# A change to a kernel

A Trainium2 kernel in raw Bass. Each change is traced through the code before it is run; then its result is given, and at the end why.

## The inputs

From the reference program:

~~~python
D_MODEL = 1024
BATCH = 1
SEQ = 256
DEPTH = 1
CHUNK = 64
N_MIXERS = 3
PLE_DIM = 256
D_FF = 4 * D_MODEL
NORM_EPS = 1e-6
SSM_GROUP = 16
SSM_GROUPS = D_MODEL // SSM_GROUP
SSM_STATE = 64
DT_MIN = 1e-3
DT_MAX = 1e-1
CONV_WIDTH = 3
FOX_HEAD_DIM = 64
FOX_HEADS = D_MODEL // FOX_HEAD_DIM
Q_BLOCK = 128
N_SSM_LAYERS = len(range(0, DEPTH, N_MIXERS))
N_CONV_LAYERS = len(range(1, DEPTH, N_MIXERS))
N_FOX_LAYERS = len(range(2, DEPTH, N_MIXERS))
DEPTH_2 = 2
GRID_W = 64
CTX_LEN = 256
HEAD_DIM = 64
BRANCH_WIDTH = D_MODEL // 2
FOURIER_GROUP_DIM = 64
FOURIER_GROUPS = BRANCH_WIDTH // FOURIER_GROUP_DIM
CONV_WIDTH_2 = BRANCH_WIDTH
CONV_KERNEL = 31
GQA_Q_HEADS = BRANCH_WIDTH // HEAD_DIM
GQA_GROUP = 4
GQA_KV_HEADS = GQA_Q_HEADS // GQA_GROUP
DIFF_QK_DIM = HEAD_DIM
DIFF_V_DIM = 2 * HEAD_DIM
DIFF_HEADS = BRANCH_WIDTH // DIFF_V_DIM
N_BRANCH = 4
FFN_HIDDEN = -(-8 * D_MODEL // (3 * 256)) * 256
ROPE_BASE = 10000.0
AXIS_ROT_DIM = HEAD_DIM // 2
EPS = 1e-6
def setup_inputs(seed=0):
    out = dict(first_inputs(seed))
    for name, value in second_inputs(seed + 1).items():
        if name != "x":
            out[name + "_2"] = value
    return out
def setup_inputs(seed=0):
    import zlib
    import numpy as np
    out = dict(_drawn_inputs(seed))
    spreads = {}
    factors = {'norm_ple': 8.0,
     'ssm_lam_re': 8.0,
     'ssm_lam_im': 2.874,
     'ssm_log_dt': 2.889,
     'ssm_b_re': 3.976,
     'ssm_b_im': 3.963,
     'ssm_c_re': 4.088,
     'ssm_c_im': 3.996,
     'norm_mix_2': 8.0,
     'conv_b_2': 8.0,
     'conv_ln_g_2': 8.0,
     'conv_ln_b_2': 8.0,
     'q_norm_2': 8.0,
     'k_norm_2': 8.0,
     'lam_q1_2': 4.267,
     'lam_k1_2': 3.067,
     'lam_q2_2': 3.862,
     'lam_k2_2': 5.504,
     'diff_norm_2': 8.0,
     'norm_ffn_2': 6.947,
     'final_norm_2': 2.908}
    for name, (base, spread) in spreads.items():
        noise = np.random.default_rng([zlib.crc32(name.encode()), seed]).standard_normal(out[name].shape)
        drawn = base * np.exp(spread * noise) if base else spread * noise
        out[name] = __import__('jax').numpy.asarray(drawn.astype(out[name].dtype))
    for name, factor in factors.items():
        out[name] = (out[name] * factor).astype(out[name].dtype)
    return out
~~~

## The kernel

This version passes the check below. Parts that the changes do not touch are left out, as marked.

~~~python
from contextlib import ExitStack
import numpy as np
import concourse.bass as bass
from concourse import mybir
F32 = mybir.dt.float32
F32R = mybir.dt.float32r
I32 = mybir.dt.int32
ALU = mybir.AluOpType
ACT = mybir.ActivationFunctionType
AX_X = mybir.AxisListType.X
P = 128
D = 1024
KD = D // P
SEQ = 256
# ... lines 15 to 75 left out
def build(nc, A, out, spill):
    ctx = ExitStack()
    with ctx:
# ... lines 79 to 91 left out
        def sem(name):
            return ctx.enter_context(nc.semaphore(name))
# ... lines 94 to 111 left out
        gb = ctx.enter_context(nc.psum_tensor("gb", [P, 4, 512], F32))
# ... lines 113 to 272 left out
        s_ac = sem("ada_group_copied")
# ... lines 274 to 462 left out
        GROUPS_ADA = ((0, 12), (12, 24), (24, 40), (40, 48))
        FIRST_ADA = GROUPS_ADA[0][1]
        RINGSEQ = [("ada", n) for n in range(FIRST_ADA)]
        ada_after, ada_tail, ada_g = {}, {}, list(range(FIRST_ADA))
# ... lines 467 to 514 left out
                else:
                    sp.wait_ge(w_ready, 2 * (last[1].m0 + last[2] + 1))
            now = RINGSEQ[g]
            if now[0] == "ada":
                l, b = divmod(now[1], ADA)
                sp.dma_start(rawv(g % RING, KD), cols(wada[l], b * 256)).then_inc(landed[g % RING], 16)
            else:
                p, (it, j) = now[1], divmod(now[2], now[1].body)
                if in_two(g):
                    for e, src in enumerate(p.halves(it, j)):
                        sp.dma_start(rawv(g % RING, p.kts[j], p.cols)[64 * e:64 * e + 64], src)\
                            .then_inc(landed[g % RING], 16)
                    return
                sp.dma_start(rawv(g % RING, p.kts[j], p.cols), p.src(it, j)).then_inc(landed[g % RING], 16)
        def toep_dma(act, i):
            act.wait_ge(s_Kc, 2 * (i + 1))
            here = slice(32 * i, 32 * i + 32)
            for j in range(CH - 1):
                low = GH * (CH - 1 - j)
                act.dma_start(toep[low:P, j, here, :], toep[0:P - low, CH - 1, here, :]).then_inc(s_T[i], 16)
        def in_two(g):
            return RINGSEQ[g][0] == "w" and RINGSEQ[g][1].halves is not None and RINGSEQ[g][2] % 2 == 1
        landed_by = []
        for g in range(len(RINGSEQ)):
            landed_by.append((landed_by[g - RING] if g >= RING else 0) + (32 if in_two(g) else 16))
        def ring_landed(eng, g):
            eng.wait_ge(landed[g % RING], landed_by[g])
        def has_landed(eng, p, it, j):
            ring_landed(eng, p.g[it * p.body + j])
        ada_acc = [gb[:, 3, 0:256], mb[:, 2, 0:256], mb[:, 3, 0:256], mb[:, 2, 0:256]]
        ada_out = [gb[:, 3, 256:320], mb[:, 2, 256:320], mb[:, 3, 256:320], mb[:, 2, 320:384]]
        def ada_block(pe, n):
            i, (n0, n1) = next((i, g) for i, g in enumerate(GROUPS_ADA) if g[0] <= n < g[1])
            ring_landed(pe, ada_g[n])
            if n == n0 and i == 3:
                pe.wait_ge(s_mod, 2)
            W, b, o = rawv(ada_g[n] % RING, KD), n - n0, ada_acc[i]
            for k in range(KD):
                c = 32 * (k % 4)
                ins = nc.tensor.matmul(o[c:c + 32, :], sc[:, k, 30 - 2 * b:62 - 2 * b], W[:, k, :],
                                       start=(b == 0 and k < 4), stop=(n == n1 - 1 and k >= 4))
            ins.then_inc(ada_used, 1)
        def ada_copy(act, i):
            act.wait_ge(ada_used, GROUPS_ADA[i][1])
            act.wait_ge(s_at, i)
            nc.scalar.copy(adat[:, :], ada_acc[i]).then_inc(s_ac, 1)
        def ada_select(pe, i):
            pe.wait_ge(s_ac, i + 1)
            for b in range(2):
                ins = nc.tensor.matmul(ada_out[i][:, 32 * b:32 * b + 32], adat[:, b * P:b * P + P],
                                       const[:, C_SEL:C_END], start=True, stop=True)
            ins.then_inc(s_at, 1)
        def lag_view(i, b):
            return mb[:, 1 + 2 * i, 256 * b:256 * b + 256]
        v_bank = [mb[:, 0, :], mb[:, 1, :], mb[:, 2, :], mb[:, 0, :]]
# ... lines 570 to 578 stand in the diff
            a, h = FINAL[n]
            eng.wait_ge(s_on2, n + 1)
            hs = slice(512 * h, 512 * h + 512)
            eng.dma_start(out[0, a * P:(a + 1) * P, hs], onat[:, a, hs]).then_inc(s_out, 16)
        @block.sync
        def _(sp):
            sp.dma_start(const[:, 0:C_DFT], A["consts"][:, 0:C_DFT]).then_inc(s_const, 16)
            vec = [(0, "b_ada_2", 96), (96, "norm_mix", 8), (104, "norm_ffn", 8), (112, "norm_ple", 8),
                   (120, "norm_final", 8)]
            vec3 = [("norm_mix_2", 16), ("norm_ffn_2", 16), ("final_norm_2", 8), ("conv_b_2", 8),
                    ("conv_ln_g_2", 8), ("conv_ln_b_2", 8), ("c_2", 8), ("c_ctx_2", 8), ("diff_norm_2", 2)]
            def rows(name):
                a = A[name]
                if len(a.shape) == 2:
                    a = a.rearrange("l n -> (l n)")
                return a.rearrange("(r p) -> r p", p=P)
            sp.dma_start(lnat[:, 0, :], A["ssm_lam_re"][0].rearrange("(q g) p -> q (g p)", g=2)).then_inc(s_lnat, 16)
            sp.wait_ge(s_lnat, 16 * 3)
            xc = A["x"][0].rearrange("(c j) d -> j c d", j=CH)
            for ri, name in enumerate(("ssm_b_re", "ssm_b_im")):
                bn = A[name][0].rearrange("(q g) p h -> (g p) q h", g=2)
                for r in range(2):
                    sp.dma_start(Bn[:, ri, 16 * r:16 * r + 16, :], bn[:, 16 * r:16 * r + 16, :]).then_inc(s_Bn, 16)
            rowg = A["norm_mix"][0].rearrange("(q g h) -> g q h", g=2, h=GH)
            for g in range(2):
                sp.dma_start(gain[64 * g:64 * g + 64, :, :], rowg[g].partition_broadcast(64)).then_inc(s_Bn, 16)
            for j in range(CH):
                sp.dma_start(h32[:, CH - 1 - j, :], xc[j]).then_inc(s_h32[j // 2], 16)
            sp.dma_start(xnat[:, :, :], A["x"][0].rearrange("(a p) d -> p a d", p=P)).then_inc(s_xnat, 16)
            c_im = A["ssm_c_im"][0].rearrange("(r q g) h p -> r g q h p", r=4, g=2)
            for r in range(4):
                for g in range(2):
                    sp.dma_start(cnat[:, 1, r, 64 * g:64 * g + 64], c_im[r, g]).then_inc(s_gn, 16)
            sp.dma_start(const[:, C_EYE:C_END], A["consts"][:, C_EYE:C_END]).then_inc(s_small, 16)
            sp.dma_start(const[:, REP:CHK + GH], A["consts"][:, C_REP:C_ALL]).then_inc(s_small, 16)
            sp.wait_ge(s_vz, 1)
            nd = 0
            for r, n, k in vec:
                sp.dma_start(vnat[r:r + k, 0, :], rows(n)).then_inc(s_vnat, 16)
                nd += 1
            for l in range(LAYERS):
                sp.dma_start(vnat[0:TAPS * 4, 1 + l, :],
                             A["conv_w_2"][l].rearrange("k (t p) -> (k t) p", p=P)).then_inc(s_vnat, 16)
                nd += 1
            r = 0
            for n, k in vec3:
                sp.dma_start(vnat[r:r + k, 3, :], rows(n)).then_inc(s_vnat, 16)
                r += k
                nd += 1
            assert nd == NVEC
            sp.wait_ge(s_vz, 4)
            sp.wait_ge(s_ss, 1)
            sp.wait_ge(s_ct5, 1)
            for j in range(CH - 1):
                low = GH * (CH - 1 - j)
# ... lines 634 to 651 left out
        def unit_view(p, j, T):
            return gb[:, 2 * unit(p, j)[0], 0:T]
        def tview(p, j, nt):
            b = 2 * unit(p, j)[0]
            return gb[:, b:b + 2, :].rearrange("p b (t n) -> p (b t) n", n=256)[:, 0:nt, :]
# ... lines 657 to 665 left out
        def gview(p, j, T):
            b = 2 * unit(p, j)[0]
            if T == 256 and p.units == 1:
                return gb[:, b, :].rearrange("p (b t) -> p b t", b=2)
            return gb[:, b:b + 2, 0:T]
# ... lines 671 to 689 left out
        def gemm_act(act, p, evac, before=None, tail=None, split_first=True):
# ... lines 691 to 782 left out
        def unused_products(n):
            for _ in range(n):
                nc.tensor.matmul(gb[:, 2, 0:2 * P], ones[:, :], ones[:, :].unsqueeze(1).to_broadcast([P, 2, P]),
# ... lines 786 to 857 left out
        def rms_head_dve(dve, T1, n, dg, count, eps):
# ... lines 859 to 864 left out
            ps = gb[:, 1, 448:464] if n in (0, 1, 5) else mb[:, nt - 1, 448:464]
# ... lines 866 to 868 left out
        def first_rms_dve(dve, T1):
# ... lines 870 to 879 left out
            inverse = gb[:, 1, 464:470]
            rsqrt_beside(T1, six[0], six[1], *(gb[:, 1, 448 + 8 * i:454 + 8 * i] for i in range(2)), last=inverse)
# ... lines 882 to 981 left out
        def scores_pe(pe, c0, keys, two_):
# ... lines 983 to 985 left out
            o = [gb[:, (c0 + e) % 4, 0:k1 - k0] for e in range(2)]
# ... lines 987 to 1006 left out
        def exponential(act, n, c):
# ... lines 1008 to 1010 left out
            nc.scalar.activation(probs[:, c % PROBS, 0:nk(n)], gb[:, c % 4, 0:nk(n)], ACT.Exp,
                                 bias=mx[:, 0, c % 8:c % 8 + 1], scale=1.0,
                                 accum_out=mx[:, 1, c % 8:c % 8 + 1]).then_inc(s_ex, 1)
        def row_maximum(dve, n, c):
# ... lines 1015 to 1017 left out
            nc.vector.tensor_reduce(mx[:, 0, c % 8:c % 8 + 1], gb[:, c % 4, 0:nk(n)], AX_X, ALU.max, negate=True)\
# ... lines 1019 to 1253 left out
        def layer_pe(pe, l):
# ... lines 1255 to 1259 left out
            def last_modulation(i):
                if l == 0 and i == 1:
                    ada_block(pe, ada_tail["ple"][3])
# ... lines 1263 to 1327 left out
        def final_transposes(it, j):
            p = L2[LAYERS - 1]["f2", 1]
            i = 4 * it + j
            for k in ([i - 1] if i else []) + ([KD - 1] if i == KD - 1 else []):
                wait_drained(nc.tensor, p, k // 4, k % 4, 1)
                for a in range(2):
                    dst = gb[:, 1, a * P:a * P + P] if k == KD - 1 else mb[:, 2 * a + k // 4, (k % 4) * P:(k % 4) * P + P]
# ... lines 1335 to 1342 left out
        def branch4(pe, l, b, before=None):
# ... lines 1344 to 1407 left out
        def ffn2_pe(pe, p, T, pairs, after=None):
# ... lines 1409 to 1430 left out
        def layer_act(act, l):
# ... lines 1432 to 1441 left out
            gemm_act(act, q["cv"], pair_tanh(act, q["cv"], T, th2),
                     lambda it, j: ada_copy(act, 3) if l == 0 and j == 3 else None)
# ... lines 1444 to 1513 left out
        def final_view(a, part):
            return (mb[:, 2 * a, :], mb[:, 2 * a + 1, 0:3 * P], gb[:, 1, a * P:a * P + P])[part]
# ... lines 1516 to 1909 left out
        def _(act):
# ... lines 1911 to 1944 left out
            nc.scalar.copy(x[:, :, 0:SEQ], gb[:, :, :].rearrange("p b (k t) -> p (b k) t", k=2)).then_inc(s_x1, 1)
# ... lines 1946 to 1950 left out
                                   lag_view(i, b).rearrange("p (q h) -> p q h", h=GH))\
                        .then_inc(s_Kc, 1)
                toep_dma(act, i)
            def turn_lags(i):
                act.wait_ge(s_KT, i + 1)
                banks = ((mb[:, 1, :], mb[:, 3, :]), (gb[:, 1, :], gb[:, 2, :]))[i]
                for b in range(2):
                    ins = nc.scalar.copy(KT[:, 2 * i:2 * i + 2, b, :], banks[b].rearrange("p (r n) -> p r n", r=2))
                ins.then_inc(s_KTc, 1)
            def f_row_zero(r):
                act.wait_ge(s_Bb, 1)
                if r == 3:
                    act.wait_ge(s_U, 1)
                if r == 2:
                    act.wait_ge(s_vt, 1)
                for ri in range(2):
                    nc.scalar.copy(Fg[r][:, :, ri, 0, :], Bb[:, ri, 8 * r:8 * r + 8, :]).then_inc(s_F0, 1)
            f_row_zero(0)
            f_row_zero(1)
            act.wait_ge(s_fp5, 1)
            nc.scalar.copy(fac[:, :], gb[:, 3, 0:NCH]).then_inc(s_fac, 1)
            act.wait_ge(s_ct5, 1)
            act.wait_ge(s_vz, 3)
            nc.scalar.copy(Ct[:, 0, :, 0:GH], gb[:, 1, :].rearrange("p (q h) -> p q h", h=GH)).then_inc(s_Ctc, 1)
            nc.scalar.mul(Ct[:, 1, :, 0:GH], gb[:, 2, :].rearrange("p (q h) -> p q h", h=GH), -1.0).then_inc(s_Ctc, 1)
            act.wait_ge(s_vt, 1)
            nc.scalar.copy(vecs[:, :], gb[:, 1, 0:480]).then_inc(s_vc, 1)
            def silu_tanh():
                act.wait_ge(s_vc, 1)
                act.wait_ge(s_vz, 2)
                A1.add(nc.scalar.activation(sc[:, :, 30:31], vecs[:, V_C:V_C + 8].rearrange("p (k o) -> p k o", o=1),
                                            ACT.Tanh, scale=0.5))
                A1.add(nc.scalar.activation(sc[:, :, 31:32], vecs[:, V_CC:V_CC + 8].rearrange("p (k o) -> p k o", o=1),
                                            ACT.Tanh, scale=0.5))
                A1.wait()
                act.sem_inc(s_th, 1)
            def v_copy(r):
                act.wait_ge(s_w1u, 8 * (r + 1))
                nc.scalar.copy(V[:, :, :, 8 * r:8 * r + 8].rearrange("p c r q -> p q r c"),
                               v_bank[r].rearrange("p (q r c) -> p q r c", r=2, c=NCH)).then_inc(s_Vc, 1)
            for q in range(PAIRS):
                if q == 4:
                    silu_tanh()
                if q in (12, 20):
                    f_row_zero(2 + (q - 12) // 8)
                if q == 24:
                    turn_lags(0)
                act.wait_ge(s_w1t, q + 1)
                if q >= 4:
                    act.wait_ge(s_w1u, q - 3)
                nc.scalar.copy(w1[:, q % 4, :, :], turn_bank(q)[:, 0:256].rearrange("p (r m) -> p r m", r=2))\
                    .then_inc(s_w1, 1)
                if q % 8 == 0 and q:
                    v_copy(q // 8 - 1)
            v_copy(3)
# ... lines 2006 to 2012 stand in the diff
            def gelu_tanh(d):
                act.wait_ge(s_yw, d + 1)
                nc.scalar.activation(gl[:, d % 2, 2, :], gl[:, d % 2, 1, :], ACT.Tanh,
                                     scale=0.7978845608028654 * 0.044715).then_inc(s_yt, 1)
            def gelu_hi(d):
                act.wait_ge(s_yg, d + 1)
                nc.scalar.mul(xh[:, d, home("glu", SEQ)], gated_view(d), 0.5).then_inc(s_xh, 1)
            for d in range(KD):
                gelu_square(d)
                if d:
                    gelu_hi(d - 1)
                gelu_tanh(d)
                if d == 3:
                    act.wait_ge(s_E, 4)
                    act.wait_ge(s_S, 1)
# ... lines 2028 to 2033 stand in the diff
            def relu(it, j):
                multiplied(act, p_m1, it, j)
                nc.scalar.activation(two(th, j % 2, SEQ), gview(p_m1, j, SEQ), ACT.Relu)\
                    .then_inc(drained[unit(p_m1, j)[0]], 1)
                act.wait_ge(s_r, 4 * it + (j + 1))
                nc.scalar.copy(hidh[:, slice(it * 8 + 2 * j, it * 8 + 2 * j + 2), :], two(pr, j % 2, SEQ)).then_inc(s_rq, 1)
            gemm_act(act, p_m1, relu)
            ada_copy(act, 1)
            gemm_act(act, p_m2, lambda it, j: None, tail=lambda: squares_act(act, 1, sqr), split_first=False)
            act.wait_ge(s_pn, 1)
            nc.scalar.copy(pth[:, :, :], gb[:, 3, :].rearrange("p (k t) -> p k t", k=2)).then_inc(s_ph, 1)
            act.dma_start(cxnat[:, :, :], A["ctx_2"][0].rearrange("(a p) d -> p a d", p=P)).then_inc(s_cx, 16)
            operand_act(act, 1, sqr)
            def context_copy(it, j):
                i = (4 * it + j - 3) // 2
                if 4 * it + j == 1:
                    ada_copy(act, 2)
                if 4 * it + j in (3, 5):
                    act.wait_ge(s_cxt, i + 1)
                    nc.scalar.copy(x[:, 4 * i:4 * i + 4, SEQ:SEQ + CTX],
                                   mb[:, 0:2, :].rearrange("p b (k t) -> p (b k) t", k=2)).then_inc(s_cxc, 1)
                if 4 * it + j == 7:
                    act.wait_ge(s_cxc, 2)
                    for i, dst in enumerate((sqr[:, 0:2, SEQ:SEQ + CTX], cxsq2[:, :, :])):
                        nc.scalar.activation(dst, x[:, 4 + 2 * i:6 + 2 * i, SEQ:SEQ + CTX], ACT.Square)\
                            .then_inc(s_ca, 1)
            gemm_act(act, p_pl, pair_tanh(act, p_pl, SEQ), context_copy,
                     lambda: squares_act(act, 2, sqr), split_first=False)
            for l in range(LAYERS):
                layer_act(act, l)
            square_final_part(1)
            square_final_part(2)
            for n, (a, part) in enumerate(FINAL):
                if n % 2 == 0:
                    final_store(act, n)
        @block.gpsimd
        def _(pool):
            nc.gpsimd.memset(vnat[:, :, :], 0.0).then_inc(s_vz, 1)
            nc.gpsimd.memset(ones[:, :], 1.0).then_inc(s_ones, 1)
            nc.gpsimd.memset(sc[:, :, :], 0.0).then_inc(s_vz, 1)
            nc.gpsimd.memset(Ct[:, :, :, GH:], 0.0).then_inc(s_vz, 1)
            nc.gpsimd.memset(zeros[:, :, :], 0.0).then_inc(s_vz, 1)
            pool.wait_ge(s_lnat, 16 * 3)
            c_re = A["ssm_c_re"][0].rearrange("(r q g) h p -> r g q h p", r=4, g=2)
            for r in range(4):
                for g in range(2):
                    pool.dma_start(cnat[:, 0, r, 64 * g:64 * g + 64], c_re[r, g]).then_inc(s_cnat, 16)
            pool.dma_start(Db, A["ssm_d"][0].rearrange("(k g h) -> k g h", k=4, h=GH)
                           .partition_broadcast(GH)).then_inc(s_Db, 16)
            pool.dma_start(Dg, A["norm_mix"][0].rearrange("(k g h) -> k g h", k=4, h=GH)
                           .partition_broadcast(GH)).then_inc(s_Db, 16)
            P1 = Tally(pool, s_pool)
            def pstep(ins):
                P1.add(ins)
                P1.wait()
# ... lines 2089 to 2163 left out
        def gemm_pe(pe, p, T, X, need=None, after=None, lead=()):
# ... lines 2165 to 2168 left out
            def leading():
                for j in sorted(set(j for j, b in lead)):
                    wait_drained(pe, p, 0, j)
                pe.wait_ge(w_ready, 2 * (p.m0 + lead[-1][0]) + lead[-1][1] + 1)
                kt = p.kts[0]
                for k in range(kt):
                    need(0, 0, k)
                    XH, XL = X(0, k)
                    for j, b in lead:
                        ins = products(gview(p, j, T)[:, b, :], split_half(wh, p, j, b), split_half(wl, p, j, b), k,
                                       XH, XL, k == 0 and (b == 0 or T > 256),
                                       k == kt - 1 and ((j, 1 - b) not in lead or b == 1 or T > 256))
                        if k == kt - 1:
                            ins.then_inc(mm_done, 1)
            def turn(it):
                for j in range(p.body):
                    m = p.m0 + j
                    kb = j % p.units
                    kt = p.kts[j]
                    if it == 0 and j == 0 and lead:
                        leading()
                    if kb == 0 and (it or (j, 0) not in lead):
                        wait_drained(pe, p, it, j)
                    g = gview(p, j, T)
                    for b in range(2):
                        if it == 0 and (j, b) in lead:
                            continue
                        pe.wait_ge(w_ready, it * (2 * p.body) + (2 * m + b + 1))
                        H, L = split_half(wh, p, j, b), split_half(wl, p, j, b)
                        for k in range(kt):
                            if need is not None and b == 0:
                                need(it, j, k)
                            XH, XL = X(j, kb * kt + k)
                            ins = products(g[:, b, :], H, L, k, XH, XL, kb == 0 and k == 0,
                                           kb == p.units - 1 and k == kt - 1)
                        ins.then_inc(mm_done, 1)
                    i = it * p.body + j
                    if (p.name, i) in ada_after:
                        ada_block(pe, ada_after[p.name, i])
                    if after is not None:
                        after(i)
            for it in range(p.n // p.body):
                turn(it)
            for n in ada_tail.get(p.name, ())[0:3]:
                ada_block(pe, n)
        @block.tensor
        def _(pe):
            pe.wait_ge(s_const, 16)
            pe.wait_ge(s_ones, 1)
            pe.wait_ge(s_lnat, 16 * 3)
            for a in range(2):
                nc.tensor.transpose(mb[:, 1, 32 * a:32 * a + 32], lnat[:, a, :], ident[0:PAIRS, 0:PAIRS])
            pe.wait_ge(s_ldt, 1)
            nc.tensor.transpose(mb[:, 1, 64:96], lnat[:, 2, :], ident[0:PAIRS, 0:PAIRS]).then_inc(s_lt, 1)
            def warm(n, bank):
# ... lines 2224 to 2230 stand in the diff
                    ins = nc.tensor.transpose(gb[:, k // 2, (k % 2) * 256 + a * P:(k % 2) * 256 + a * P + P],
                                              xnat[:, a, k * P:k * P + P], ident)
            ins.then_inc(s_xt, 1)
            pe.wait_ge(s_lc, 1)
            pe.wait_ge(s_xg, CH)
            for g in range(GROUPS):
                ins = nc.tensor.transpose(mb[:, g // 16, (g % 16) * NCH:(g % 16) * NCH + NCH],
                                          xg[:, g, :, :], ident[0:NCH, 0:NCH])
            ins.then_inc(s_U, 1)
            pe.wait_ge(s_x1, 1)
            pe.wait_ge(s_small, 32)
            pe.wait_ge(s_chk, 1)
            for a in range(2):
                ins = nc.tensor.matmul(gb[:, 3, GH * a:GH * a + GH], const[:, REP:CHK], chk[:, a, :], start=True, stop=True)
            ins.then_inc(s_fp5, 1)
            pe.wait_ge(s_cnat, 16 * 8)
            pe.wait_ge(s_gn, 16 * 8)
            for ri in range(2):
                for r in range(4):
                    ins = nc.tensor.transpose(gb[:, 1 + ri, r * P:r * P + P], cnat[:, ri, r, :], ident)
            ins.then_inc(s_ct5, 1)
            pe.wait_ge(s_vnat, 16 * NVEC)
            pe.wait_ge(s_Ctc, 2)
            for a in range(4):
                ins = nc.tensor.transpose(gb[:, 1, a * P:a * P + P], vnat[:, a, :], ident)
            ins.then_inc(s_vt, 1)
            def w1_transposes(q):
                if q % 8 == 0:
                    pe.wait_ge(s_F, q // 8 + 1)
                    pe.wait_ge(s_F0, 2 * (q // 8 + 1))
                if q == 2:
                    pe.wait_ge(s_vc, 1)
                if q >= 3:
                    pe.wait_ge(s_w1, q - 2 if q < 26 else q - 1)
                for ri in range(2):
                    ins = nc.tensor.transpose(turn_bank(q)[:, ri * P:ri * P + P], Fg[q // 8][:, q % 8, ri, :, :], ident)
                ins.then_inc(s_w1t, 1)
            lo_, hi_ = slice(0, 64), slice(64, 128)
            def v_products(q):
                pe.wait_ge(s_w1, q + 1)
                if q == 24:
                    pe.wait_ge(s_Vc, 1)
                for ri in range(2):
                    for g in range(2):
                        c = (q % 8) * 64 + ri * 32
                        ins = nc.tensor.matmul(v_bank[q // 8][64 * g:64 * g + 64, c:c + NCH],
                                               w1[:, q % 4, ri, 64 * g:64 * g + 64], U[:, 2 * q + g, :],
                                               start=True, stop=True)
                ins.then_inc(s_w1u, 1)
            halves = (lo_, hi_)
            def k_products(i):
                banks = ((mb[:, 1, :], mb[:, 3, :]), (gb[:, 1, :], gb[:, 2, :]))[i]
                for blk in range(4):
                    for ri in range(2):
                        for c in range(4):
                            q = 16 * i + 4 * blk + c
                            for b, rows in enumerate(halves):
                                ins = nc.tensor.matmul(banks[b][32 * c:32 * c + 32, P * blk:P * blk + P],
                                                       Ct[rows, ri, q, :],
                                                       Fg[q // 8][rows, q % 8, ri, :, :].rearrange("p j h -> p (j h)"),
                                                       start=(ri == 0), stop=(ri == 1))
                ins.then_inc(s_KT, 1)
            def skip_products():
                pe.wait_ge(s_KTc, 1)
                pe.wait_ge(s_sk, 1)
                for i in range(2):
                    for b in range(2):
                        nc.tensor.matmul(lag_view(i, b), ident[0:GH, :],
                                         Db[:, 2 * i:2 * i + 2].rearrange("p k (q b) h -> p b k q h", b=2)[:, b],
                                         start=(b == 0), stop=False)
            def k_back(i):
                pe.wait_ge(s_KTc, i + 1)
                pick = ident.rearrange("p (c h) -> p c h", h=32)[:, :, 0:GH]
                for blk in range(4):
                    for b in range(2):
                        o = 64 * blk
                        r, h = 2 * i + blk // 2, blk % 2
# ... lines 2308 to 2314 stand in the diff
                    if n == 0:
                        pe.wait_ge(s_sc, 1)
                    ada_block(pe, n)
                if q == 24:
                    pe.wait_ge(s_w1, 24)
                    pe.wait_ge(s_Vc, 2)
                    k_products(0)
                if q < PAIRS:
                    w1_transposes(q)
                if q:
                    v_products(q - 1)
            pe.wait_ge(s_w1, PAIRS)
            k_products(1)
# ... lines 2328 to 2334 stand in the diff
            def y_products(d):
                if d >= 2:
                    pe.wait_ge(s_yv, d - 1)
                if d % 2 == 0:
                    pe.wait_ge(s_E, d // 2 + 1)
                if d % 4 == 0:
                    pe.wait_ge(s_Kc, 4)
                    pe.wait_ge(s_T[d // 4], 16 * (CH - 1))
                o = [[mb[32 * c:32 * c + 32, 2 * (d % 2) + b, 0:P] for b in range(2)] for c in range(4)]
                for b in range(2):
                    for c in range(4):
                        g = 2 * (4 * d + c) + b
                        nc.tensor.matmul(o[c][b], U[:, g, :], toep[:, :, g, :], start=True, stop=False)
                if d == 0:
                    pe.wait_ge(s_S, 1)
                for ri in range(2):
                    for c in range(4):
                        q = 4 * d + c
                        for b, rows in enumerate(halves):
                            ins = nc.tensor.matmul(o[c][b], S[rows, :, ri, q], E[rows, q, ri, :, :],
                                                   start=False, stop=(ri == 1))
# ... lines 2356 to 2361 stand in the diff
                        pe.wait_ge(s_xl, 8 * n + k + 1)
                return need
            def selection(group, at):
                return lambda i: ada_select(pe, group) if i == at else None
            gemm_pe(pe, p_glu, SEQ, X2("glu", SEQ), operand(0), selection(0, 0))
            norm_pe(pe, 0, sqr, diag, lambda: ada_block(pe, ada_tail["glu"][3]))
            gemm_pe(pe, p_m1, SEQ, X2(0, SEQ), operand(1), lead=THREE)
            def hidden(it, j, k):
                if k == 0:
                    pe.wait_ge(s_hl, 4 * (j % 4) + 4)
            gemm_pe(pe, p_m2, SEQ, lambda j, k: (hidh[:, k, :], hidl[:, k, :]), hidden,
                    selection(1, 1))
            def p_transposes():
                pe.wait_ge(s_p, 16)
                all_drained(pe, p_m2)
                for k in range(2):
                    for a in range(2):
                        ins = nc.tensor.transpose(gb[:, 3, k * 256 + a * P:k * 256 + a * P + P],
                                                  pnat[:, a, k * P:k * P + P], ident)
                ins.then_inc(s_pn, 1)
            p_transposes()
            norm_pe(pe, 1, sqr, diag, lambda: ada_block(pe, ada_tail["mlp2"][3]))
            def operand_p(it, j, k):
                if it == 0:
                    if j == 0:
                        pe.wait_ge(s_xl, 16 + k + 1)
                    if j == 1 and k == 0:
                        pe.wait_ge(s_pl, 1)
            def context_transposes(i):
                if i == 1:
                    ada_select(pe, 2)
                if i == 7:
                    pe.wait_ge(s_cxc, 2)
                    context_sums_pe(pe)
                if i not in (1, 3):
                    return
                c = (i - 1) // 2
                if c == 0:
                    pe.wait_ge(s_cx, 16)
                else:
                    pe.wait_ge(s_cxc, 1)
                for k in range(4):
                    for a in range(2):
                        o = (k % 2) * 256 + a * P
                        ins = nc.tensor.transpose(mb[:, k // 2, o:o + P],
                                                  cxnat[:, a, (4 * c + k) * P:(4 * c + k + 1) * P], ident)
                ins.then_inc(s_cxt, 1)
            gemm_pe(pe, p_pl, SEQ, lambda j, k: (pth[:, k, :], ptl[:, k, :]) if j % 2 else X2(1, SEQ)(j, k), operand_p,
                    context_transposes, THREE[0:2])
            first_norm_pe(pe)
            for l in range(LAYERS):
                layer_pe(pe, l)
        @block.vector
        def _(dve):
            D1 = Tally(dve, s_dve)
# ... lines 2417 to 2506 left out
            def f_group(r):
# ... lines 2508 to 2514 left out
                pv = gb[:, 0, 0:16 * J].rearrange("p (r j q) -> p r j q", r=2, j=J)
# ... lines 2516 to 2518 left out
                for ri, op in ((0, ALU.subtract), (1, ALU.add)):
                    for q0, q1 in ((0, 3), (3, 6), (6, 8)):
                        n = q1 - q0
                        shape = [P, n, J, GH]
                        tmp = gb[:, 0, 16 * J:16 * J + n * J * GH].rearrange("p (q j h) -> p q j h", q=n, h=GH)
# ... lines 2524 to 2538 left out
            dve.wait_ge(s_fac, 1)
            step(v.tensor_tensor(U[:, :, :], mb[:, :, :].rearrange("p b (g c) -> p (b g) c", c=NCH),
                                 fac[:, :].unsqueeze(1).to_broadcast([P, GROUPS, NCH]), ALU.mult))
            dve.sem_inc(s_Uc, 1)
            f_group(1)
            f_group(2)
            f_group(3)
            dve.wait_ge(s_Db, 32)
            step(v.tensor_tensor(Db, Db, Dg, ALU.mult))
            v.tensor_tensor(Db, Db, const[0:GH, C_EYE:C_SEL].unsqueeze(1).unsqueeze(1)
                            .to_broadcast([GH, 4, 16, GH]), ALU.mult).then_inc(s_sk, 1)
            dve.wait_ge(s_T0, 16 * (CH - 1))
            step(v.memset(S[:, 0, :, :], 0.0))
            G4 = NCH // 8
            Sg = S[:, :, :, :].rearrange("p (g i) r q -> p g i r q", i=8)
            Vg = V[:, :, :, :].rearrange("p (g i) r q -> p g i r q", i=8)
            def advance(nxt, cur, add, i, n):
                t = tS[:, 0:n, :, :]
                ar = aP[:, (1, CH)[i], 0, :].unsqueeze(1).unsqueeze(1).to_broadcast([P, n, 2, PAIRS])
                ai = aS[:, i, :, :].unsqueeze(1).to_broadcast([P, n, 2, PAIRS])
                D1.add(v.tensor_tensor(t, cur[:, :, ::-1, :], ai, ALU.mult))
                turned = D1.n
                if add is not nxt:
                    D1.add(v.tensor_tensor(nxt, cur, ar, ALU.mult))
                    dve.wait_ge(s_dve, turned)
                    D1.add(v.tensor_tensor(t, t, add, ALU.add))
                    D1.wait()
                    D1.add(v.tensor_tensor(nxt, nxt, t, ALU.add))
                else:
                    u = tS[:, 2:2 + n, :, :]
                    D1.add(v.tensor_tensor(u, cur, ar, ALU.mult))
                    dve.wait_ge(s_dve, turned)
                    D1.add(v.tensor_tensor(nxt, nxt, t, ALU.add))
                    D1.wait()
                    D1.add(v.tensor_tensor(nxt, nxt, u, ALU.add))
                D1.wait()
            dve.wait_ge(s_Vc, 4)
            step(v.tensor_copy(Sg[:, :, 1], Vg[:, :, 0]))
            for i in range(1, 7):
                advance(Sg[:, :, i + 1], Sg[:, :, i], Vg[:, :, i], 0, G4)
            advance(Sg[:, 1:G4, 0], Sg[:, 0:G4 - 1, 7], Vg[:, 0:G4 - 1, 7], 0, G4 - 1)
            for g in range(2, G4):
                nxt = Sg[:, g:g + 1, 0]
                advance(nxt, Sg[:, g - 1:g, 0], nxt, 1, 1)
            dve.wait_ge(s_E, 3)
            n_c = (G4 - 1, 7, PAIRS)
            c0 = [Sg[:, 1:G4, 0, ri, :].unsqueeze(2).to_broadcast([P, *n_c]) for ri in range(2)]
            pa = [aP[:, 1:CH, ri, :].unsqueeze(1).to_broadcast([P, *n_c]) for ri in range(2)]
            L = [Sg[:, 1:G4, 1:8, ri, :] for ri in range(2)]
            t0, t1 = (a[:, 0:(G4 - 1) * 7 * PAIRS].rearrange("p (g n q) -> p g n q", g=G4 - 1, q=PAIRS)
                      for a in (w1[:, :, :, :].rearrange("p a r m -> p (a r m)"), tE))
            for ri, op in ((0, ALU.subtract), (1, ALU.add)):
                D1.add(v.tensor_tensor(t0, pa[0], c0[ri], ALU.mult))
                step(v.tensor_tensor(t1, pa[1], c0[1 - ri], ALU.mult))
                step(v.tensor_tensor(L[ri], L[ri], t0, ALU.add))
                step(v.tensor_tensor(L[ri], L[ri], t1, op))
# ... lines 2595 to 2602 stand in the diff
            def gelu_argument(d):
                dve.wait_ge(s_y2, d + 1)
                y, w = y_view(d), gl[:, d % 2, 1, :]
                v.scalar_tensor_tensor(w, w, 1.0 / 0.044715, y, ALU.add, ALU.mult).then_inc(s_yw, 1)
            def gelu_gate(d):
                dve.wait_ge(s_yt, d + 1)
                y, t, g = y_view(d), gl[:, d % 2, 2, :], gated_view(d)
                v.scalar_tensor_tensor(g, t, 1.0, y, ALU.add, ALU.mult).then_inc(s_yg, 1)
            def gelu_lo(d):
                dve.wait_ge(s_xh, d + 1)
                v.scalar_tensor_tensor(xl[:, d, home("glu", SEQ)], gated_view(d), 0.5,
                                       xh[:, d, home("glu", SEQ)].bitcast(F32),
                                       ALU.mult, ALU.subtract).then_inc(s_xl, 1)
            for d in range(KD + 1):
                if d < KD:
                    turn_y(d)
                if d < 2:
                    e_half(3, d)
                if d:
                    gelu_gate(d - 1)
                if d < KD:
                    gelu_argument(d)
                if d:
                    gelu_lo(d - 1)
            def gated_residual(p, T, more=None):
                trips = p.n // p.body
                def turn(it):
                    for j in range(0, p.body, 2):
                        s = (j // 2) % 2
                        wait_drained(dve, p, it, j, 1)
                        multiplied(dve, p, it, j + 1)
                        b, n, per = unit(p, j + 1)
                        v.scalar_tensor_tensor(two(pr, s, T), two(th, s, T), 1.0, gview(p, j + 1, T),
                                               ALU.add, ALU.mult)\
                            .then_inc(drained[b], 1)
                        wait_drained(dve, p, it, j + 1, 1)
                        f = it * p.body + j
                        D1.add(v.scalar_tensor_tensor(x[:, f:f + 2, 0:T], two(pr, s, T), 0.5, x[:, f:f + 2, 0:T],
                                                      ALU.mult, ALU.add))
                        squares(D1, sqr, f, 2, slice(0, T), more=more)
                for it in range(trips):
                    turn(it)
                D1.wait()
                dve.sem_inc(s_res, 1)
            modulation_part(dve, D1, 0)
            gated_residual(p_glu, SEQ)
            norm_dve(dve, D1, 0, vec(V_NFFN), sqr, diag)
            def hid_turn(it):
                for j in range(p_m1.body):
                    s = j % 2
                    hs = slice(it * 8 + 2 * j, it * 8 + 2 * j + 2)
                    wait_drained(dve, p_m1, it, j, 1)
                    v.tensor_tensor(two(pr, s, SEQ), two(th, s, SEQ), two(th, s, SEQ), ALU.mult).then_inc(s_r, 1)
                    dve.wait_ge(s_rq, it * 4 + (j + 1))
                    v.tensor_tensor(hidl[:, hs, :], two(pr, s, SEQ), hidh[:, hs, :].bitcast(F32), ALU.subtract)\
                        .then_inc(s_hl, 1)
# ... lines 2659 to 2675 left out
            v.tensor_tensor(ptl[:, :, :], gb[:, 3, :].rearrange("p (k t) -> p k t", k=2), pth[:, :, :].bitcast(F32),
# ... lines 2677 to 2687 left out
            rsqrt_beside(D1, rs[:, 0, 0:2], rs[:, 1, 0:2], gb[:, 3, 448:450], gb[:, 3, 456:458], last=rs[:, 2, 0:2])
# ... lines 2689 to 2720 left out
~~~

## The check

Each version is built for the chip and then run in the instruction-level simulator with its race detector on. The run must end, and the outputs must be finite and agree with the reference within bounds. A version can fail by a data race, a semaphore race, a deadlock, NaN or inf, wrong values, a read of memory that it has not written, or a refusal by the build. The simulator fills memory that was never written with NaN and refuses most reads of bytes that still belong to an earlier tile. The race detector takes semaphore waits and drains, with what follows from them, as order. Queue order serves between TensorE's matmuls and transposes, except in the row-tile case below; on another engine it does not order a compute instruction's write after an earlier compute instruction's read, whatever the distance. It also counts as data races, when nothing orders them, two engines on one PSUM bank and 32-partition quadrant, reads included; two matmuls from different row tiles of one tiling mode into one bank and quadrant; and two Pool instructions in which different Q7 cores both read or both write the same 16 partitions, the cores being counted from each operand's start partition. A wait on an engine's compute instruction covers its earlier compute instructions. Most reads of SBUF or PSUM bytes last written under another tensor's name are refused, padding included.

## Change 1, to the kernel above

~~~diff
--- before.py
+++ after.py
@@ -570,9 +570,9 @@
         def turn_bank(q):
             return (gb[:, 2, :], mb[:, 3, :], gb[:, 1, :])[q % 3] if q < 24 else gb[:, 1 + q % 2, :]
         def y_view(d):
-            return gb[:, 1 + 2 * (d % 2), 0:SEQ]
+            return gb[:, 1 + d % 2, 0:SEQ]
         def gated_view(d):
-            return gb[:, 1 + 2 * (d % 2), SEQ:2 * SEQ]
+            return gb[:, 1 + d % 2, SEQ:2 * SEQ]
         block = ctx.enter_context(nc.Block())
         FINAL = [(a, h) for a in range(2) for h in range(2)]
         def final_store(eng, n):
@@ -2006,7 +2006,6 @@
             turn_lags(1)
             copy_lags(0)
             copy_lags(1)
-            ada_copy(act, 0)
             def gelu_square(d):
                 act.wait_ge(s_yv, d + 1)
                 nc.scalar.activation(gl[:, d % 2, 1, :], y_view(d), ACT.Square).then_inc(s_y2, 1)
@@ -2028,6 +2027,7 @@
                 if 3 <= d < 7:
                     split_hi(act, (p_glu, 0, (d - 3) // 2), (d - 3) % 2)
             gelu_hi(KD - 1)
+            ada_copy(act, 0)
             gemm_act(act, p_glu, pair_tanh(act, p_glu, SEQ), tail=lambda: squares_act(act, 0, sqr), split_first=False)
             act.dma_start(pnat[:, :, :], A["p"][0, 0].rearrange("(a p) d -> p a d", p=P)).then_inc(s_p, 16)
             operand_act(act, 0, sqr)
@@ -2224,7 +2224,7 @@
                 for _ in range(n):
                     nc.tensor.matmul(gb[:, bank, :], ones[:, :], ones[:, :].unsqueeze(1).to_broadcast([P, 4, P]),
                                      start=True, stop=True)
-            warm(32, 3)
+            warm(5, 3)
             pe.wait_ge(s_xnat, 16)
             for k in range(KD):
                 for a in range(2):
@@ -2308,7 +2308,7 @@
                         ins = nc.tensor.matmul(lag_view(i, b)[:, o:o + 64], KT[:, r, b, P * h:P * h + P], pick,
                                                start=False, stop=(blk == 3 and b == 1))
                 ins.then_inc(s_K, 1)
-            BEFORE = {8: (0,), 16: (1,), 24: (2,)}
+            BEFORE = {12: (0,), 20: (1,), 28: (2,)}
             pe.wait_ge(s_Uc, 1)
             for q in range(PAIRS + 1):
                 for n in BEFORE.get(q, ()):
@@ -2328,7 +2328,7 @@
             skip_products()
             k_back(0)
             k_back(1)
-            for n in range(3, FIRST_ADA):
+            for n in range(3, 6):
                 ada_block(pe, n)
             pe.wait_ge(s_T0, 16 * (CH - 1))
             pe.wait_ge(s_Vc, 4)
@@ -2356,6 +2356,8 @@
                 ins.then_inc(s_Y, 1)
             for d in range(KD):
                 y_products(d)
+                if 6 + d < FIRST_ADA:
+                    ada_block(pe, 6 + d)
             def operand(n):
                 def need(it, j, k):
                     if j == 0 and it == 0:
@@ -2595,8 +2597,6 @@
             dve.sem_inc(s_S, 1)
             def turn_y(d):
                 dve.wait_ge(s_Y, d + 1)
-                if d == 1:
-                    dve.wait_ge(s_ac, 1)
                 v.transpose(y_view(d).rearrange("p (c j) -> p j c", j=CH),
                             mb[:, 2 * (d % 2):2 * (d % 2) + 2, 0:P].rearrange("p a (j h) -> p j a h", j=CH))\
                     .then_inc(s_yv, 1)
~~~

### Trace

1. The hunks in order.
   - `y_view`/`gated_view`: odd d moves from gb bank 3 to gb bank 2; even d stays in bank 1.
   - `ada_copy(act, 0)` moves from before the gelu loop to after `gelu_hi(KD - 1)`.
   - `warm(32, 3)` becomes `warm(5, 3)`, on gb bank 3.
   - `BEFORE` places ada blocks 0, 1, 2 at q = 12, 20, 28.
   - After `k_back(1)` only blocks 3 to 5 run.
   - Blocks 6 to 11 follow `y_products(0)` to `y_products(5)`.
   - `turn_y` loses its wait on `s_ac` >= 1 at d = 1.

2. First writes of bank 2 by the new views. `turn_y(1)` writes gb[:, 2, 0:256]. Earlier users are `turn_bank` for odd q >= 24, `k_products(1)` (banks 1 and 2), and ACT's reads in `turn_lags(1)`. Can the DVE write meet one of them? `turn_y(1)` waits `s_Y` >= 2. PE reached `y_products(0)` only past `pe.wait_ge(s_Kc, 4)`, and `s_Kc` comes from `copy_lags`, issued by ACT after `turn_lags(1)`. A wait on an engine's compute instruction covers its earlier compute instructions, so those reads and the PE writes before them are finished. The same chain serves `turn_y(0)` in bank 1.

3. Steady use of bank 2. For d = 3, `turn_y(3)` overwrites y of d = 1. DVE's `gelu_gate(1)` read it and incremented `s_yg`; ACT's `gelu_hi(1)` waited on that, and DVE's `gelu_lo(1)` waited on `s_xh` before `turn_y(3)`. ACT's `gelu_square(1)` precedes `gelu_hi(1)` on ACT, so `s_xh` covers it. Columns 256:512 of `gated_view(1)` are rewritten by `gelu_gate(3)`, after `s_yt` >= 4; DVE's read in `gelu_lo(1)` comes before `gelu_argument(3)` increments `s_yw`, which ACT needs for `gelu_tanh(3)`. That closes the round trip. Even d keeps its bank and the same relations.

4. Does `p_glu` now collide with bank 2? `gview` gives base bank `2 * unit`, so bank 2 is a product bank, while the last y (d = 7) sits in bank 2 as well. Before `p_glu` writes there, PE runs j = 0 with `need`: `pe.wait_ge(s_xl, 8 * n + k + 1)` with n = 0, k = 0..7, so it passes `s_xl` >= 8 first. The eighth increment is `gelu_lo(7)`, DVE's last access to `gated_view(7)`, and it waited for `gelu_hi(7)` on ACT. `p_glu` is called without `lead`, so no product skips this. The k = 0 write of j = 0 happens after only `s_xl` >= 1, so its bank matters: which unit it holds comes from an unseen `unit`. For j = 0 of the first trip the natural value is bank 0, whose only earlier users are the x transposes and their ACT copy, and DVE's `f_group` scratch, all finished by then. If j = 0 spanned banks 0 and 1, even-d views in bank 1 would have collided in the old layout too; the old layout left bank 2 free, however, so an assignment of unit 1 to j = 0 is the one unseen risk.

5. Other users of bank 2. `unused_products` writes gb bank 2, and no printed line calls it between `k_products(1)` and `p_glu`. Scores and the norm code come later.

6. Bank 3 now belongs to the ada accumulation. Before block 0, ACT's `fac` copy read gb[:, 3, 0:NCH]. Block 0 waits `s_sc`, whose producer needs `silu_tanh`, issued by ACT after that copy; the line that increments `s_sc` is left out. Moving block 0 from q = 8 to q = 12 only delays it. Blocks 0 to 11 all start only at `b == 0 and k < 4`. Does a start by `y_products` clear its bits? Those matmuls write mb, and the Trainium skill's PSUM page limits the clear to the bank written and its quadrants. No other instruction touches gb bank 3 between block 0 and `ada_copy(act, 0)`.

7. The count. Loop: q = 12, 20, 28, all within 0..32, give three. `range(3, 6)` gives three. `6 + d < FIRST_ADA` with FIRST_ADA = 12 holds for d = 0..5, giving 6..11. Twelve increments of `ada_used` meet `ada_copy`'s wait for 12. Should block 12 follow and raise it to 13, all increments come from PE in order, so the wait still means block 11 is done.

8. Deadlock through the ring: ACT's `split_hi` at d = 3 needs the first `p_glu` weights, which are ring entries from 12 on and reuse slots of ada blocks. RING is left out; at worst all blocks up to 11 must be consumed. With ACT stopped at that split, it has finished `gelu_square(3)`, `gelu_hi(2)` and `gelu_tanh(3)`. DVE finishes trip 3 and in trip 4 can do `turn_y(4)` and `gelu_gate(3)` before `gelu_argument(4)` blocks. So `s_yv` can reach 5. PE's `y_products(5)` needs `s_yv` >= 4, and `y_products(4)` needs `s_E` >= 3, which DVE already waited on. Hence block 11 is reached without ACT, the slots are freed, and ACT goes on. `s_E` >= 4 and `s_S`, which ACT waits for, come from `e_half(3, 1)` in trip 1 and earlier.

9. Deadlock through `s_ac`: PE's `ada_select(pe, 0)` runs after j = 0 of `p_glu` and waits `s_ac` >= 1. ACT reaches `ada_copy` after `gelu_hi(7)`, needing only `s_yg` 8 and `ada_used` 12. The first `p_glu` halves are split by ACT at d = 3 and 4, before the copy, so PE can pass j = 0. The select writes bank 3 columns 256:320 only after the copy has read that bank.

10. The removed `s_ac` wait on DVE protected bank 3 from `turn_y(1)`; DVE no longer writes that bank there. `ada_copy` leaving the front of the loop also removes ACT's early wait on `ada_used` 12. What could lean on it? ACT then writes `gl`, `xh` and `wh`; blocks 6 to 11 read `sc` and ring slots. The ring is already refilled in this phase in the passing order, so its slots cannot double as those buffers. Allocations are left out, but nothing printed ties `sc` to them.

11. `adat` is written later and read by the select as before; `ada_copy(act, 1)` waits `s_at` >= 1.

12. `warm(5, 3)` removes 27 products that nobody reads. The x transposes overwrite bank 3 with their own results before ACT copies it, so no byte is left unwritten.

13. Weighing: no certain fault appears. The riskiest new access is `gated_view(7)` in bank 2 ahead of the `p_glu` products; it is closed by `pe.wait_ge(s_xl, 8 * n + k + 1)`, given that j = 0 works in bank 0. The forecast is a pass.

Verdict before the run: it passes the check (chance of passing: 86 in 100).

### Result

The version passed the check.

## Why change 1 passed

A near version deadlocked:

~~~text
DeadlockException: Deadlock detected!
simulate(): machine quiescent with 53 timeline(s) still parked — deadlock:
  core 0 I-18938: parked on SemWait { wait: SyncWait { sync_type: semaphore, id: 167, ant_name: Some("y_squared"), wait_mode: sem_ge_imm, wait_value: Some(1), wait_reg: None }, receive_overhead_ns: 7 }
  core 0 I-228: parked on SemWait { wait: SyncWait { sync_type: semaphore, id: 130, ant_name: Some("ada_block_used"), wait_mode: sem_ge_imm, wait_value: Some(11), wait_reg: None }, receive_overhead_ns: 0 }
[cut]
~~~

From that version to this one:

~~~diff
--- before.py
+++ after.py
@@ -571,7 +571,7 @@
             return (gb[:, 2, :], mb[:, 3, :], gb[:, 1, :])[q % 3] if q < 24 else gb[:, 1 + q % 2, :]
         def y_view(d):
-            return gb[:, 1 + 2 * (d % 2), 0:SEQ]
+            return gb[:, 1 + d % 2, 0:SEQ]
         def gated_view(d):
-            return gb[:, 1 + 2 * (d % 2), SEQ:2 * SEQ]
+            return gb[:, 1 + d % 2, SEQ:2 * SEQ]
         block = ctx.enter_context(nc.Block())
         FINAL = [(a, h) for a in range(2) for h in range(2)]
@@ -2007,5 +2007,4 @@
             copy_lags(0)
             copy_lags(1)
-            ada_copy(act, 0)
             def gelu_square(d):
                 act.wait_ge(s_yv, d + 1)
@@ -2029,4 +2028,5 @@
                     split_hi(act, (p_glu, 0, (d - 3) // 2), (d - 3) % 2)
             gelu_hi(KD - 1)
+            ada_copy(act, 0)
             gemm_act(act, p_glu, pair_tanh(act, p_glu, SEQ), tail=lambda: squares_act(act, 0, sqr), split_first=False)
             act.dma_start(pnat[:, :, :], A["p"][0, 0].rearrange("(a p) d -> p a d", p=P)).then_inc(s_p, 16)
@@ -2329,5 +2329,5 @@
             k_back(0)
             k_back(1)
-            for n in range(3, 7):
+            for n in range(3, 6):
                 ada_block(pe, n)
             pe.wait_ge(s_T0, 16 * (CH - 1))
@@ -2357,6 +2357,6 @@
             for d in range(KD):
                 y_products(d)
-                if 7 + d < FIRST_ADA:
-                    ada_block(pe, 7 + d)
+                if 6 + d < FIRST_ADA:
+                    ada_block(pe, 6 + d)
             def operand(n):
                 def need(it, j, k):
@@ -2598,6 +2598,4 @@
             def turn_y(d):
                 dve.wait_ge(s_Y, d + 1)
-                if d == 1:
-                    dve.wait_ge(s_ac, 1)
                 v.transpose(y_view(d).rearrange("p (c j) -> p j c", j=CH),
                             mb[:, 2 * (d % 2):2 * (d % 2) + 2, 0:P].rearrange("p a (j h) -> p j a h", j=CH))\
~~~

The easiest place to break was a cycle through group 0's copy. `ada_copy` waits for `ada_used` >= 12, yet blocks 6 to 11 now follow `y_products(0)` to `y_products(5)`, and from d = 2 those need `s_yv` >= d - 1. ACT must therefore serve the first trips of the gelu loop before the copy, and `ada_copy(act, 0)` after `gelu_hi(KD - 1)` lets it.

The near version kept the copy before the loop. There PE used blocks 0 to 6, then 7, 8 and 9 after `y_products(0)` to `y_products(2)`: ten. `y_products(3)` needs `s_yv` >= 2, hence `turn_y(1)`. DVE stops earlier, in `gelu_argument(0)`, on `s_y2` >= 1: the message's parked `y_squared`. ACT cannot run `gelu_square(0)` before its twelfth block. The parked `ada_block_used` >= 11 agrees with a count of ten; its owner is likely a ring refill, in lines left out. Behind `s_y2`, `s_ac` at d = 1 would have closed a second cycle (not run alone).

The late copy needs gb bank 3 intact, so odd views move to bank 2 and the `s_ac` wait goes. Moving the copy and dropping that wait while odd views stayed in bank 3 would let `turn_y(1)` overwrite unread sums (not run). The deciding rule comes from the code: a wait cannot precede, on its engine, work its increments depend on.

On a chip. No chip run of this version is shown, and a pass in the simulator leaves that open.

The trace in hindsight. The forecast was right. Step 8 decided it: with ACT held at its first split, `s_yv` reaches 5 and `y_products(5)` needs 4, so block 11 runs; step 9 closes `s_ac`.

Step 2's list is false: "Earlier users are `turn_bank` for odd q >= 24, `k_products(1)`". Bank 2 also held the x transposes of k = 4 and 5, the ri = 1 `cnat` transposes and `turn_bank` for q % 3 == 0 below 24, with their ACT copies; the same `s_Kc` chain orders them.

Step 4 guessed `unit` for j = 0, step 5 unseen calls of `unused_products`, step 6 the producer of `s_sc`, step 8 `e_half` and the ring size, step 10 the allocations. The pass settles these for the checker.

To carry over. When producer steps are moved inside a loop, check that no engine serving that loop waits, ahead of its own part, for the full count of those steps. If the wait moves behind the loop, check that the accumulator's bank stays unused until the copy.
